# A change to a kernel

A Trainium2 kernel in raw Bass. Each change is traced through the code before it is run; then its result is given, and at the end why.

## The inputs

From the reference program:

~~~python
D_MODEL = 2048
BATCH = 1
SEQ = 128
DEPTH = 1
DEC_BATCH = 1
DEC_SEQ = 512
PAST_LEN = 256
GRID_W = 64
N_HEADS = 16
Q_LORA = 512
KV_LORA = 256
D_NOPE = 128
D_ROPE = 64
D_V = 128
ROPE_FREQS = D_ROPE // 4
ROPE_BASE = 10000.0
Q_BLOCK = 128
GM_WIDTH = 2048
GM_GROUPS = 8
GM_GC = GM_WIDTH // GM_GROUPS
CHUNK = 128
N_EXPERTS = 16
D_FF_EXPERT = D_MODEL // 2
EC_FACTOR = 2
IN_SPLITS = (Q_LORA, KV_LORA, D_ROPE, GM_WIDTH, GM_WIDTH, D_MODEL, D_MODEL)
IN_WIDTH = sum(IN_SPLITS)
EPS = 1e-6
kernel_name = "hybrid_mla_gmlp_ec_diffusion_step"
_drawn_inputs = setup_inputs
def setup_inputs(seed: int = 0) -> dict:
    key = jax.random.key(seed)
    ks = jax.random.split(key, 32)
    f = jnp.float32
    nrm = lambda k, shape, s: jax.random.normal(k, shape, f) * s
    L, D, H = DEPTH, D_MODEL, N_HEADS
    return {
        'x_prompt': nrm(ks[0], (BATCH, SEQ, D), 1.0),
        'x_sample': nrm(ks[1], (DEC_BATCH, DEC_SEQ, D), 1.0),
        'c': nrm(ks[2], (DEC_BATCH, D), 1.0),
        'cache_ckv': nrm(ks[3], (DEC_BATCH, L, PAST_LEN, KV_LORA), 1.0),
        'cache_krope': nrm(ks[4], (DEC_BATCH, L, PAST_LEN, D_ROPE), 1.0),
        'c_ctx': nrm(ks[5], (D,), 1.0),
        'g_attn': 1.0 + nrm(ks[6], (L, D), 0.02),
        'g_ffn': 1.0 + nrm(ks[7], (L, D), 0.02),
        'w_ada': nrm(ks[8], (L, D, 6 * D), 0.5 * D ** -0.5),
        'b_ada': nrm(ks[9], (L, 6 * D), 0.02),
        'w_in': nrm(ks[10], (L, D, IN_WIDTH), D ** -0.5),
        'g_qa': 1.0 + nrm(ks[11], (L, Q_LORA), 0.02),
        'w_qb': nrm(ks[12], (L, Q_LORA, H * (D_NOPE + D_ROPE)), Q_LORA ** -0.5),
        'g_kv': 1.0 + nrm(ks[13], (L, KV_LORA), 0.02),
        'w_uk': nrm(ks[14], (L, KV_LORA, H, D_NOPE), KV_LORA ** -0.5),
        'w_uv': nrm(ks[15], (L, KV_LORA, H, D_V), KV_LORA ** -0.5),
        'w_o_mla': nrm(ks[16], (L, H * D_V, D), (H * D_V) ** -0.5),
        'g_sgu': 1.0 + nrm(ks[17], (L, GM_WIDTH), 0.02),
        'w_s': nrm(ks[18], (L, GM_GROUPS, CHUNK, CHUNK), CHUNK ** -0.5),
        'b_s': 1.0 + nrm(ks[19], (L, GM_GROUPS, CHUNK), 0.02),
        'w_o_gm': nrm(ks[20], (L, GM_WIDTH, D), GM_WIDTH ** -0.5),
        'w_out': nrm(ks[21], (L, D, D), D ** -0.5),
        'w_router': nrm(ks[22], (L, D, N_EXPERTS), D ** -0.5),
        'w_e1': nrm(ks[23], (L, N_EXPERTS, D, D_FF_EXPERT), D ** -0.5),
        'w_e3': nrm(ks[24], (L, N_EXPERTS, D, D_FF_EXPERT), D ** -0.5),
        'w_e2': nrm(ks[25], (L, N_EXPERTS, D_FF_EXPERT, D), D_FF_EXPERT ** -0.5),
        'g_final': 1.0 + nrm(ks[26], (D,), 0.02),
    }
def setup_inputs(seed=0):
    import zlib
    import numpy as np
    out = dict(_drawn_inputs(seed))
    spreads = {}
    factors = {'cache_ckv': 8.0,
     'cache_krope': 8.0,
     'g_attn': 2.893,
     'g_ffn': 8.0,
     'g_qa': 8.0,
     'w_qb': 2.703,
     'g_kv': 2.708,
     'w_uk': 3.105,
     'g_sgu': 8.0,
     'b_s': 8.0,
     'g_final': 2.896}
    for name, (base, spread) in spreads.items():
        noise = np.random.default_rng([zlib.crc32(name.encode()), seed]).standard_normal(out[name].shape)
        drawn = base * np.exp(spread * noise) if base else spread * noise
        out[name] = __import__('jax').numpy.asarray(drawn.astype(out[name].dtype))
    for name, factor in factors.items():
        out[name] = (out[name] * factor).astype(out[name].dtype)
    return out
~~~

## The kernel

This version passes the check below. Parts that the changes do not touch are left out, as marked.

~~~python
from contextlib import ExitStack
import numpy as np
import concourse.bass as bass
from concourse import mybir
ALU = mybir.AluOpType
ACT = mybir.ActivationFunctionType
AX = mybir.AxisListType
F32 = mybir.dt.float32
F32R = mybir.dt.float32r
U32 = mybir.dt.uint32
P = 128
D = 2048
KT = D // P
N_CTX, N_LAT = 128, 512
N_TOK = N_CTX + N_LAT
TT = N_TOK // P
N_PAST = 256
Q_LORA, KV_LORA, D_ROPE = 512, 256, 64
HEADS, D_NOPE, D_V = 16, 128, 128
D_Q = D_NOPE + D_ROPE
ROPE_FREQS = D_ROPE // 4
# ... lines 22 to 24 left out
EXPERTS, D_FF = 16, D // 2
CAP_LAT, CAP_CTX = 2 * N_LAT // EXPERTS, 2 * N_CTX // EXPERTS
SLOTS = CAP_LAT + CAP_CTX
NC = 512
KG = 4
PIECE = KG * NC
# ... lines 31 to 34 left out
SM_SCALE = float(D_NOPE + D_ROPE) ** -0.5
# ... lines 36 to 41 left out
        self.hi, self.split, self.used = sem(f"{name}_hi"), sem(f"{name}_split"), sem(f"{name}_used")
        self.n_stage, self.n_w = n_stage, n_w
class Map:
    def __init__(self, nc, at):
        self.nc, self.at = nc, at
    def new(self, name, shape, dtype):
        size = 4 * int(np.prod(shape[1:]))
        t = self.nc.alloc_sbuf_tensor_at(name, list(shape), dtype, offset=self.at)
        self.at += (size + 31) // 32 * 32
        assert self.at <= SBUF_TO, (name, self.at)
        return t
def phase_semaphores(ctx, nc, M):
    made = []
    ctx.callback(lambda: M.finished.append(made))
    def sem(name):
        made.append(nc.alloc_semaphore(name))
        return made[-1]
# ... lines 59 to 72 left out
def product(pe, out, x_hi, x_lo, w_hi, w_lo, first, last):
    pe.matmul(out, x_hi, w_hi, start=first, stop=False)
    pe.matmul(out, x_hi, w_lo, start=False, stop=False)
    return pe.matmul(out, x_lo, w_hi, start=False, stop=last)
def pool_wait(pool, sem, value, passed):
    pool.wait_ge(sem, value)
    pool.sem_inc(passed, 1)
def x_tile(I, t):
    return I["x_prompt"][0] if t == 0 else I["x_sample"][0, bass.ts(t - 1, P), :]
def dense_piece(pe, st, n, g, wslot, W, x_hi, x_lo, acc, acc_ready, acc_free, evacuated, width=NC):
# ... lines 83 to 99 left out
def phase_front(nc, M, I, W, O):
    m = Map(nc, M.phase_at)
    hT_at = m.at
    M.hT_hi = m.new("hT_hi", [P, KT, N_TOK], F32R)
    M.hT_lo = m.new("hT_lo", [P, KT, N_TOK], F32R)
    M.hT_end = m.at
# ... lines 106 to 115 left out
    M.qk_at = m.at
# ... lines 117 to 132 left out
    M.qaT_hi, M.qaT_lo = (m.new(f"qaT_{h}", [P, KG, N_TOK], F32R) for h in ("hi", "lo"))
    m.at = kr_at
    M.krT_hi, M.krT_lo = (m.new(f"krT_{h}", [P, N_KEY], F32R) for h in ("hi", "lo"))
# ... lines 136 to 141 left out
    m.at = kr_at + 2 * 4 * N_KEY
# ... lines 143 to 149 left out
    shift = m.new("mod_shift", [P, KG, 2, 2, 2], F32)
    st = m.new("x_stats", [P, 4, TT], F32)
# ... lines 152 to 157 left out
    M.hw_raw = Map(nc, W.at).new("hw_raw", [P, 2, HW_ALL], F32)
    first = Map(nc, M.phase_at)
    M.ckvT = first.new("ckvT", [P, 2, N_KEY], F32)
    M.ckvT_hi, M.ckvT_lo = (first.new(f"ckvT_{h}", [P, 2, N_KEY], F32R) for h in ("hi", "lo"))
    M.hw_in, M.kv_full, M.kv_in = [M.pool_sem("hw_in0"), M.pool_sem("hw_in1")], M.pool_sem("kv_full_in"), M.pool_sem("kv_in")
    N_CH = 2 + 4 * D // NC
# ... lines 164 to 170 left out
    with ExitStack() as ctx:
        sem = phase_semaphores(ctx, nc, M)
# ... lines 173 to 178 left out
        x_sq, x_var, x_std, x_inv, x_hat, x_tr, ev_act, ev_dve = (
# ... lines 180 to 192 left out
        M.front_stored = [(st_sem[t], 16 * n_stores(N_CH)) for t in range(TT)] + [(mod_out, 64 * BLOCKS)]
# ... lines 194 to 356 left out
        def _(act):
# ... lines 358 to 364 left out
            def turned(t):
# ... lines 366 to 369 left out
            def rows(g):
# ... lines 371 to 462 left out
        def _(dve):
            def scaled(t):
# ... lines 465 to 470 left out
            def turned(t):
# ... lines 472 to 776 left out
def phase_heads(nc, M, I, W):
# ... lines 778 to 789 left out
    M.x_raw_at = M.phase_at + 4 * (2 * KT + KG) * N_TOK
    M.x_raw = Map(nc, M.x_raw_at).new("xT_raw", [P, 2, KG, N_TOK], F32)
    M.proj_w_in, M.proj_x_in = [M.pool_sem(f"proj_w_in{b}") for b in range(4)], [M.pool_sem(f"proj_x_in{b}") for b in range(2)]
# ... lines 793 to 804 left out
    with ExitStack() as ctx:
        sem = phase_semaphores(ctx, nc, M)
        pair = [ctx.enter_context(nc.psum_tensor(f"h_ps{b}", [P, 2, NC], F32)) for b in range(4)]
# ... lines 808 to 814 left out
        M.o_out = o_out
# ... lines 816 to 826 left out
        def own(n):
# ... lines 828 to 832 left out
        def cols(u):
# ... lines 834 to 857 left out
        def _(act):
# ... lines 859 to 878 left out
            def exp(a, u):
# ... lines 880 to 882 left out
                act.activation(prob[u % 2][:].rearrange("p (c n) -> p c n", c=2), lat_scores(u), ACT.Exp, bias=red[:, 1, cols(u)],
                               scale=SM_SCALE, accum_out=red[:, 2, cols(u)]).then_inc(exp_ok, 1)
# ... lines 885 to 933 left out
        def _(dve):
            lo = lambda out, src, hi: dve.tensor_tensor(out, src, hi.bitcast(F32), ALU.subtract)
# ... lines 936 to 1030 left out
        def _(pe):
# ... lines 1032 to 1074 left out
            def scores(a, u):
# ... lines 1076 to 1089 left out
                rows = bass.ts(u + 1, P)
# ... lines 1091 to 1141 left out
def phase_projects(nc, M, I, W):
    m = Map(nc, M.phase_at)
    x_hi, x_lo = (m.new(f"xT_{h}", [P, KT, N_TOK], F32R) for h in ("hi", "lo"))
# ... lines 1145 to 1149 left out
    turned = Map(nc, W.hi_at + 8 * PIECE).new("m_turned", [P, 2, KG, P], F32)
    rows = Map(nc, W.lo_at + 8 * PIECE)
# ... lines 1152 to 1155 left out
    ones = m.new("ones", [P, P], F32)
    M.shift_logit = m.new("shift_logit", [P, 2, EXPERTS], F32)
    M.squares = m.new("x_squares", [P, D // NC, TT], F32)
    M.logitT = m.new("logitT", [EXPERTS, N_TOK], F32)
    res_tmp, junk, xg_T, g_row = (more[:, t, :] for t in range(4))
    shift_w = junk.rearrange("p (k r e) -> p k r e", k=KT, r=2)
    first_xg = Map(nc, M.x_raw_at).new("xg_first", [P, 2, TT, NC], F32)
# ... lines 1163 to 1173 stand in the diff
    WT = {GM: I["w_o_gm"], MLA: I["w_o_mla"], OUT: I["w_out"]}
    PER = KG * N_CH
    N_PIECES = 3 * PER
    M.ew_landed = [M.pool_sem(f"ew_landed{n}") for n in range(8)]
    with ExitStack() as ctx:
        new = phase_semaphores(ctx, nc, M)
        sem = lambda n: new(f"proj_{n}")
        ps = [ctx.enter_context(nc.psum_tensor(f"p_ps{b}", [P, NC], F32)) for b in range(8)]
        w_in, w_h, w_split, w_used = M.proj_w_in, sem("w_hi"), sem("w_split"), sem("w_used")
        x_in, x_h, x_l = M.proj_x_in, sem("x_hi"), sem("x_lo")
        acc_ready, acc_free = sem("acc_ready"), sem("acc_free")
        side_in = [M.pool_sem(f"proj_side_in{t}") for t in range(TT)]
        gate_in, stored = M.pool_sem("proj_gate_in"), [M.pool_sem(f"proj_stored{t}") for t in range(TT)]
        turn_out = [M.pool_sem(f"proj_turn_out{b}") for b in range(2)]
        res, tr, tr_ev, first_h, first_l = sem("res"), sem("tr"), sem("tr_ev"), sem("first_hi"), sem("first_lo")
        w_r_in, shift_in, ones_ok = sem("w_router_in"), sem("shift2_in"), sem("ones_ok")
# ... lines 1190 to 1195 stand in the diff
        def chunk(s, i):
            return N_CH * s + i
# ... lines 1198 to 1246 left out
        def _(pool):
# ... lines 1248 to 1265 left out
            for c in range(3 * N_CH):
                s, i = c // N_CH, c % N_CH
                for t in range(TT):
                    pool.wait_ge(res, TT * c + t + 1)
                    if s == MLA and i < N_CH - 1:
                        n = TT * i + t
                        pool.wait_ge(tr_ev, n + 1)
                        pool.dma_start(M.mT.rearrange("(j p) n -> p j n", p=P)[:, i * KG:(i + 1) * KG, bass.ts(t, P)],
                                       turned[:, n % 2]).then_inc(turn_out[n % 2], 16)
                    elif s != MLA:
                        dst = M.ma if s == GM else M.xn
                        pool.dma_start(tile(dst, t, i), side[:, t, :]).then_inc(stored[t], 16)
# ... lines 1278 to 1281 left out
                if s == OUT and i < N_CH - 1:
                    load_gate(i + 1)
# ... lines 1284 to 1299 stand in the diff
                act.wait_ge(w_in[n % 4], 16 * (n // 4 + 1))
                if n >= 2:
# ... lines 1302 to 1304 left out
                act.activation(W.hi[:, n % 2, :], stage(n), ACT.Copy).then_inc(w_h, 1)
            def x_part(s, g):
                act.wait_ge(x_in[g % 2], 16 * (x_at(s, g) // 2 + 1))
                wait_free_group(act, s, g)
                act.activation(x_hi[:, KG * g:KG * g + KG, :], x_raw[:, g % 2], ACT.Copy).then_inc(x_h, 1)
# ... lines 1310 to 1346 left out
            for n in range(KG, N_PIECES):
# ... lines 1348 to 1359 left out
                if s == OUT and r == 2:
                    last_hi()
                if s == OUT and r > KG and r % KG == 1:
                    for t in range(TT):
                        square(r // KG - 1, t)
# ... lines 1365 to 1370 stand in the diff
        @block.vector
        def _(dve):
# ... lines 1373 to 1376 left out
            def x_part(s, g):
                dve.wait_ge(x_h, x_at(s, g))
                sub(x_lo[:, KG * g:KG * g + KG, :], x_raw[:, g % 2], x_hi[:, KG * g:KG * g + KG, :]).then_inc(x_l, 1)
# ... lines 1380 to 1478 left out
        def _(pe):
# ... lines 1480 to 1511 left out
            def turn_xg(i, t):
                n = TT * i + t
                pe.wait_ge(xg_ok, n + 1)
                if i < N_CH - 1:
                    if n:
                        pe.wait_ge(xg_ev, n)
                    out = ps[5]
                else:
                    out = ps[t]
                for j in range(KG):
                    ins = pe.transpose(out[:, bass.ts(j, P)], M.xg[i][t][:, j, :], M.ident[:])
                ins.then_inc(xg_tr, 1)
            def route(i, t):
                pe.wait_ge(xg_ev, TT * i + t + 1)
                if i and t < 2:
                    pe.wait_ge(logit_sum, 2 * i - 1 + t)
                if i == 0 and t < 2:
                    pe.wait_ge(shift_ok, 1)
                x = wide(xg_T) if i < N_CH - 1 else by_j(last_T, t)
                out = ps[7][0:EXPERTS, bass.ts(t - 1, P)] if t else ps[6][0:EXPERTS, 0:P]
                for j in range(KG):
                    ins = pe.matmul(out, w_r[:, KG * i + j, :], x[:, j, :], start=(j == 0), stop=(j == KG - 1))
                ins.then_inc(logit, 1)
# ... lines 1535 to 1540 left out
            for n in range(N_PIECES):
# ... lines 1542 to 1544 left out
                for t in range(TT):
# ... lines 1546 to 1548 left out
                    if i >= 0 and g == 2:
                        if t:
                            route(i, t - 1)
# ... lines 1552 to 1563 stand in the diff
    N0 = 2 * PB
# ... lines 1565 to 1576 stand in the diff
    hT_hi, hT_lo = (m.new(f"hiddenT_{h}", [P, HK, SLOTS], F32R) for h in ("hi", "lo"))
    y = m.new("expert_y", [SLOTS, D], F32)
    assert m.at <= M.phase_at + X_END
    m = Map(nc, M.phase_at + X_END + X_END // 4)
    more_stage = [m.new(f"w_stage{n}", [P, PIECE], F32) for n in range(4, 7)]
    m = Map(nc, M.x_raw_at)
# ... lines 1583 to 1587 left out
    rows = m.new("rows", [SLOTS, EXPERTS], U32)
# ... lines 1589 to 1591 left out
    st = m.new("r_stats", [P, 4, TT], F32)
    sm = m.new("r_softmax", [P, 4, TT], F32)
# ... lines 1594 to 1596 left out
    hT_raw = Map(nc, m.at).new("hiddenT_raw", [P, HK, SLOTS], F32)
    affT = m.new("r_affT", [EXPERTS, N_TOK], F32)
    val = m.new("r_val", [EXPERTS, SLOTS], F32)
    idx = m.new("r_idx", [EXPERTS, SLOTS], U32)
# ... lines 1601 to 1613 stand in the diff
    TXG = ((0, 6), (6, 12), (12, 16))
    with ExitStack() as ctx:
        sem = phase_semaphores(ctx, nc, M)
        pair = [ctx.enter_context(nc.psum_tensor(f"e_ps{b}", [P, 2, NC], F32)) for b in range(4)]
        s = Stream(sem, "ew", NS, NW, M.ew_landed)
        gathered, scattered = M.pool_sem("gathered"), M.pool_sem("scattered")
# ... lines 1620 to 1629 stand in the diff
        l_x, l_sq, l_sum, l_var, l_std, l_inv, l_ok, l_warm, l_half, l_raw = (sem(f"last_{n}") for n in ("x", "sq", "sum", "var", "std", "inv", "ok", "warm", "half", "raw"))
        clear_finished(nc, M)
# ... lines 1632 to 1635 left out
        def _(sp):
            def load(n, slot, src):
                load_piece(sp, s, n, slot, stage(slot), src)
            def first(e, n, j0):
                for which in range(2):
                    for q in range(PB):
                        load(n + PB * which + q, (j0 + PB * which + q) % NS, E13[which][e, q])
            def last(e, n, j0):
# ... lines 1644 to 1654 stand in the diff
                load(PB + q, q, E13[1][0, q])
            with sp.Fori(0, EXPERTS - 2) as i:
                first(i + 1, NP * i + N0, 0)
                last(i, NP * i + N0 + 2 * PB, 2 * PB)
            n0 = NP * (LAST - 1) + N0
            for q in range(PB):
                load(n0 + q, q, E13[0][LAST, q])
            sp.dma_start(g_final[:], I["g_final"].rearrange("(a n) -> a n", a=1).to_broadcast((P, D))).then_inc(g_in, 16)
            last(LAST - 1, n0 + PB, 0)
            for q in range(PB):
                load(n0 + 2 * PB + q, q, E13[1][LAST, q])
            last(LAST, n0 + 3 * PB, 0)
        @block.gpsimd
        def _(pool):
            pool.sem_inc(y_free, 1)
            pool.sem_inc(x_tr, 3)
# ... lines 1671 to 1679 stand in the diff
                pool_wait(pool, idx_s, 2 * e + 2, passed)
                pool_wait(pool, y_ev, 2 * e + 3, passed)
# ... lines 1682 to 1698 stand in the diff
            scatter(LAST - 1)
            def load_x(t):
                for h in range(2):
                    pool.dma_start(f_x[t % N_F][h][:], M.xn[bass.ts(t, P), bass.ts(h, D // 2)]).then_inc(f_in[t % N_F], 16)
            pool.tensor_copy(cur_s[:], rows[:, LAST:LAST + 1]).then_inc(idx_s, 1)
# ... lines 1704 to 1710 stand in the diff
                    pool_wait(pool, s.used, NW + NP * (LAST - 1) + N0 + 3 * PB, passed)
                if t == 4:
                    pool_wait(pool, h_tr, LAST + 2, passed)
                load_x(t)
            for t in range(TT):
                pool.wait_ge(f_ok, 2 * t + 2)
                dst = O["y_prompt"][0] if t == 0 else O["y_sample"][0, bass.ts(t - 1, P), :]
                for h in range(2):
                    pool.dma_start(dst[:, bass.ts(h, D // 2)], f_x[t][h][:]).then_inc(f_out[t], 16)
            pool.wait_ge(rows_y_ok, 2)
# ... lines 1721 to 1735 stand in the diff
                slot = j % NS
                uses = j // NS + 1 if i is None else N0 // NS + NP // NS * i + j // NS + 1
                w = j % NW if i is None else (N0 + j) % NW
                piece_hi(act, s, n, slot, uses, W.hi[:, w, :], stage(slot))
            def rows_hi(e, g):
                act.wait_ge(x_tr, 3 * e + g + 4)
                dst, src = turned_rows(e, g, True)
                act.activation(dst, src, ACT.Copy).then_inc(x_hi, 1)
            def silu(e):
                act.wait_ge(s.used, NW + PB if isinstance(e, int) and e == 0 else NW + N0 + NP * (e - 1) + PB)
# ... lines 1746 to 1750 left out
            def body(i, rows=True):
                n0 = NP * i + N0
                for j in range(NP):
                    hi(n0 + j + LEAD, j + LEAD, i)
                    if j == 7:
                        silu(i + 1)
                    if j == 8:
                        hidden_hi(i)
                    if j == 16 and rows:
                        rows_hi(i + 2, 0)
# ... lines 1761 to 1784 stand in the diff
            for j in range(N0):
# ... lines 1786 to 1793 stand in the diff
                act.wait_ge(h_tr, LAST + 1 + c)
                act.activation(hT_hi[:, c * HK // 2:(c + 1) * HK // 2, :], pair[3][:, c, 0:HK // 2 * SLOTS].rearrange("p (k n) -> p k n", n=SLOTS),
                               ACT.Copy).then_inc(h_hi, 1)
            def f_squares(t):
                act.wait_ge(f_in[t % N_F], 32 * (t // N_F + 1))
                for h in range(2):
                    if t + h:
                        act.wait_ge(f_sq, 2 * t + h)
                    else:
                        act.wait_ge(sil_ok, EXPERTS)
# ... lines 1804 to 1816 left out
            n0 = NP * (LAST - 1) + N0
# ... lines 1818 to 1842 left out
            act.activation(rst[:, 3:4], rst[:, 2:3], ACT.Sqrt).then_inc(l_std, 1)
        @block.vector
        def _(dve):
            dve.sem_inc(s.split, NS)
            sub = lambda out, src, part: dve.tensor_tensor(out, src, part.bitcast(F32), ALU.subtract)
            def lo(n, j, i):
                slot = j % NS
                w = j % NW if i is None else (N0 + j) % NW
                piece_lo(dve, s, n, W.lo[:, w, :], stage(slot), W.hi[:, w, :])
            def rows_lo(e, g):
# ... lines 1853 to 1858 stand in the diff
                dve.tensor_tensor(hid[:].rearrange("p (c n) -> p c n", c=2), pair[1][0:SLOTS, :, :],
                                  sil[:].rearrange("p (c n) -> p c n", c=2), ALU.mult).then_inc(hid_ok, 1)
# ... lines 1861 to 1864 left out
            def out(e, c, n_end):
                dve.wait_ge(s.used, NW + n_end)
# ... lines 1867 to 1870 left out
                dve.scalar_tensor_tensor(half(y), pair[2 + c][0:SLOTS, :, :], cur_gate[:], half(gate2), ALU.mult, ALU.mult).then_inc(y_ev, 1)
            def body(i, rows=True):
                n0 = NP * i + N0
                for j in range(NP):
# ... lines 1875 to 1880 stand in the diff
                        rows_lo(i + 2, 0)
                        rows_lo(i + 2, 1)
                    if j == 19:
                        out(i, 0, n0 + 2 * PB + 4)
                    if j == 20 and rows:
                        rows_lo(i + 2, 2)
                    if j == 23:
                        out(i, 1, n0 + 2 * PB + 8)
            half = lambda i: M.squares[:, 2 * i:2 * i + 2, :]
            dve.tensor_tensor(half(0), half(0), half(1), ALU.add).then_inc(sum2, 1)
            dve.wait_ge(sum2, 1)
            dve.tensor_tensor(st[:, 0, :], M.squares[:, 0, :], M.squares[:, 1, :], ALU.add).then_inc(sum2, 1)
            dve.wait_ge(sum2, 2)
            dve.tensor_scalar(st[:, 1, :], st[:, 0, :], 1.0 / D, EPS, ALU.mult, ALU.add).then_inc(var, 1)
            dve.wait_ge(std, 1)
            dve.reciprocal(st[:, 3, :], st[:, 2, :]).then_inc(inv, 1)
            dve.wait_ge(inv, 1)
            dve.wait_ge(log_tr, 1)
            for t in range(TT):
                dve.scalar_tensor_tensor(logits[:, t, :], pair[1][:, 0, bass.ts(t, EXPERTS)], st[:, 3, t:t + 1], M.shift_logit[:, min(t, 1), :],
                                         ALU.mult, ALU.add).then_inc(log_ok, 1)
            dve.wait_ge(log_ok, TT)
# ... lines 1903 to 1908 stand in the diff
                dve.wait_ge(ex_inv, t + 1)
                dve.tensor_scalar(aff[:, t, :], aff[:, t, :], sm[:, 3, t:t + 1], None, ALU.mult).then_inc(aff_ok, 1)
# ... lines 1911 to 1914 left out
            rounds = [(0, N_LAT, 8 * r) for r in range(CAP_LAT // 8)] + [(N_LAT, N_TOK, CAP_LAT + 8 * r) for r in range(CAP_CTX // 8)]
# ... lines 1916 to 1927 left out
            dve.tensor_scalar(idx_f[:, 0:CAP_LAT], idx_f[:, 0:CAP_LAT], float(N_CTX), None, ALU.add).then_inc(picks, 1)
            dve.wait_ge(pick_tr, 1)
            dve.tensor_copy(rows[:], pair[3][0:SLOTS, 0, EXPERTS:2 * EXPERTS]).then_inc(pick_ok, 1)
# ... lines 1931 to 1946 stand in the diff
                dve.wait_ge(f_sq, 2 * t + 2)
                dve.tensor_tensor(fst[:, 2, t:t + 1], fst[:, 0, t:t + 1], fst[:, 1, t:t + 1], ALU.add).then_inc(f_sum, 1)
                dve.wait_ge(f_sum, t + 1)
                dve.tensor_scalar(fst[:, 2, t:t + 1], fst[:, 2, t:t + 1], 1.0 / D, EPS, ALU.mult, ALU.add).then_inc(f_var, 1)
# ... lines 1951 to 1974 left out
            n0 = NP * (LAST - 1) + N0
# ... lines 1976 to 2002 left out
            dve.tensor_scalar(rst[:, 2:3], rst[:, 2:3], 1.0 / D, EPS, ALU.mult, ALU.add).then_inc(l_var, 1)
# ... lines 2004 to 2006 left out
            for h in range(2):
                c = bass.ts(h, D // 2)
                dve.scalar_tensor_tensor(xg[:, c], xg[:, c], rst[:, 4:5], g_final[0:SLOTS, c], ALU.mult, ALU.mult).then_inc(l_ok, 1)
        @block.tensor
        def _(pe):
# ... lines 2012 to 2034 stand in the diff
                pe.wait_ge(y_ev, 2 * e + 1)
                for k in range(HK):
                    ins = pe.transpose(pair[3][:, k // (HK // 2), bass.ts(k % (HK // 2), SLOTS)], hid[:, bass.ts(k, P)], M.ident[0:SLOTS, 0:SLOTS])
                ins.then_inc(h_tr, 1)
            def last_up(n, w):
                pe.wait_ge(s.split, n + 1 + NS)
                for c in range(2):
                    for j in range(2):
                        k = KT - 2 + j
                        cols = slice(j * D_FF + c * NC, j * D_FF + (c + 1) * NC)
# ... lines 2045 to 2052 left out
            def down(e, n, c, q, w):
# ... lines 2054 to 2056 left out
                for j in range(2):
                    k = 2 * q + j
                    for cc in range(2):
                        cols = slice(j * D // 2 + cc * NC, j * D // 2 + (cc + 1) * NC)
                        ins = product(pe, pair[2 + c][0:SLOTS, cc, :], hT_hi[:, k, :], hT_lo[:, k, :], W.hi[:, w, cols], W.lo[:, w, cols], k == 0, k == HK - 1)
                ins.then_inc(s.used, 1)
            def down_plain(c, q, j):
                pe.wait_ge(s.landed[j % NS], 16 * (N0 // NS + NP // NS * (LAST - 1) + j // NS + 1))
                for jj in range(2):
                    k = 2 * q + jj
                    for cc in range(2):
# ... lines 2068 to 2082 stand in the diff
                        down(i, n0 + j, c, q, (N0 + j) % NW)
                        if j == 16 and rows:
                            turn_rows(i + 2, 0)
                            turn_rows(i + 2, 1)
                        if j == 20 and rows:
                            turn_rows(i + 2, 2)
# ... lines 2089 to 2091 left out
            for t in range(TT):
                pe.wait_ge(aff_ok, t + 1)
                out = pair[2][0:EXPERTS, 0, bass.ts(t - 1, P)] if t else pair[2][0:EXPERTS, 1, 0:P]
                pe.transpose(out, aff[:, t, :], M.ident[:]).then_inc(aff_tr, 1)
            pe.wait_ge(picks, 1)
            pe.transpose(pair[3][0:SLOTS, 0, 0:EXPERTS], val[:], M.ident[0:EXPERTS, 0:EXPERTS])
            pe.transpose(pair[3][0:SLOTS, 0, EXPERTS:2 * EXPERTS], idx_f[:], M.ident[0:EXPERTS, 0:EXPERTS])
# ... lines 2099 to 2112 stand in the diff
            pe.wait_ge(sil_ok, LAST)
            for q in range(PB):
                up(n0 + q, q, (N0 + q) % NW, pair[0])
# ... lines 2116 to 2138 left out
def rope_angles():
    t = np.arange(N_LAT)
    inv = 1.0 / (10000.0 ** (np.arange(ROPE_FREQS, dtype=np.float32) / ROPE_FREQS))
    inv = inv.astype(np.float32)
    return np.stack([(t // 64).astype(np.float32)[:, None] * inv, (t % 64).astype(np.float32)[:, None] * inv], 1)
def constants():
# ... lines 2145 to 2150 left out
    turned = np.roll(sin.reshape(N_TOK, 2, D_ROPE // 2), 1, 1).reshape(N_TOK, D_ROPE)
# ... lines 2152 to 2155 left out
def build(nc, I, O, phases=99):
    outer = ExitStack()
    M, W = Names(), Names()
    M.finished = []
    M.pool_sem = lambda name: outer.enter_context(nc.semaphore(name))
    keep = Map(nc, SBUF_FROM)
    M.ident = keep.new("ident", [P, P], F32)
    M.c_st = keep.new("c_st", [P, KT, 32], F32)
    W.at = keep.at
    W.stage = keep.new("w_stage", [P, 4, PIECE], F32)
    W.hi_at = keep.at
    W.hi = keep.new("w_hi", [P, 3, PIECE], F32R)
    W.lo_at = keep.at
    W.lo = keep.new("w_lo", [P, 3, PIECE], F32R)
    M.phase_at = keep.at
    dram = lambda name, shape: nc.dram_tensor(name, shape, F32, kind="Internal").ap()
    M.mod = dram("mod", [2, 6 * D])
    M.acts = dram("acts", [N_TOK, 4 * D])
    M.oaT = dram("oaT", [D, N_TOK])
# ... lines 2175 to 2181 stand in the diff
    M.kvT_hi_d, M.kvT_lo_d = (rounded(f"kvT_{h}_d", [P, 3, N_KEY]) for h in ("hi", "lo"))
    M.ckvT_d = dram("ckvT_d", [P, 2, N_TOK])
# ... lines 2184 to 2202 left out
def front_inputs(c, c_ctx, g_attn, w_ada, b_ada):
    w = w_ada[0].reshape(P, KT, 6 * D)
    first = w[:, :, 0:2 * D].reshape(P, A1, 2, 2, KG, 2, 2, P)
    first = first.transpose(4, 1, 0, 2, 3, 5, 6, 7).reshape(KG, A1, P, PIECE)
# ... lines 2207 to 2210 left out
    cols = np.concatenate([cs, by_tile(b[0:D]), by_tile(b[D:2 * D]), by_tile(g)], 1)
# ... lines 2212 to 2227 left out
def kernel(**inputs):
# ... lines 2229 to 2231 left out
    arrays, I, O = {}, {}, {}
    front = {n: np.asarray(inputs[n]) for n in ("c", "c_ctx", "g_attn", "w_ada", "b_ada")}
    mix = {n: np.asarray(inputs[n]) for n in ("cache_ckv", "cache_krope", "w_s", "b_s")}
    own = {n: np.asarray(inputs[n]) for n in ("w_qb", "w_uk", "w_uv")}
# ... lines 2236 to 2244 left out
        I[name] = nc.dram_tensor(f"in_{name}", a.shape, mybir.dt.from_np(a.dtype), kind="ExternalInput").ap()
# ... lines 2246 to 2250 left out
~~~

## The check

Each version is built for the chip and then run in the instruction-level simulator with its race detector on. The run must end, and the outputs must be finite and agree with the reference within bounds. A version can fail by a data race, a semaphore race, a deadlock, NaN or inf, wrong values, a read of memory that it has not written, or a refusal by the build. The simulator fills memory that was never written with NaN and refuses most reads of bytes that still belong to an earlier tile. The race detector takes semaphore waits and drains, with what follows from them, as order. Queue order serves between TensorE's matmuls and transposes, except in the row-tile case below; on another engine it does not order a compute instruction's write after an earlier compute instruction's read, whatever the distance. It also counts as data races, when nothing orders them, two engines on one PSUM bank and 32-partition quadrant, reads included; two matmuls from different row tiles of one tiling mode into one bank and quadrant; and two Pool instructions in which different Q7 cores both read or both write the same 16 partitions, the cores being counted from each operand's start partition. A wait on an engine's compute instruction covers its earlier compute instructions. Most reads of SBUF or PSUM bytes last written under another tensor's name are refused, padding included.

## Change 1, to the kernel above

~~~diff
--- before.py
+++ after.py
@@ -1163,11 +1163,11 @@
     third_xg = Map(nc, W.hi_at + 8 * PIECE).new("xg_third", [P, 4, NC], F32)
     wide = lambda t: t.rearrange("p (j n) -> p j n", j=KG)
     last_T = Map(nc, M.phase_at).new("xg_last_T", [P, KG, N_TOK], F32)
-    last_xg = Map(nc, M.phase_at + 4 * KT * N_TOK).new("xg_last", [P, KG, N_TOK], F32)
+    last_xg = Map(nc, M.phase_at + 4 * KT * N_TOK).new("xg_last", [P, TT, NC], F32)
     by_j = lambda x, t: x[:, :, bass.ts(t, P)]
     M.xg = [[wide(first_xg[:, i, t, :]) for t in range(TT)] for i in range(2)]
     M.xg.append([wide(third_xg[:, t, :] if t < 4 else more[:, t, :]) for t in range(TT)])
-    M.xg.append([by_j(last_xg, t) for t in range(TT)])
+    M.xg.append([wide(last_xg[:, t, :]) for t in range(TT)])
     N_CH = D // NC
     GM, MLA, OUT = range(3)
     XT = {GM: M.obT, MLA: M.oaT, OUT: M.mT}
@@ -1190,6 +1190,7 @@
         gain_in, gain_ok, xg_ok, sq_ok = M.pool_sem("proj_gain_in"), sem("gain2_ok"), sem("xg_ok"), sem("sq_ok")
         xg_tr, xg_ev, logit, logit_sum = sem("xg_tr"), sem("xg_ev"), sem("logit"), sem("logit_sum")
         shift_mul, shift_sum, shift_ok = sem("shift_mul"), sem("shift_sum"), sem("shift_ok")
+        M.xn_stored, M.h2_stored = stored, [M.pool_sem(f"proj_h2_stored{i}") for i in range(D // NC)]
         clear_finished(nc, M)
         block = ctx.enter_context(nc.Block(no_gpsimd_drain=True))
         stage = lambda n: W.stage[:, n % 4, :]
@@ -1284,16 +1285,18 @@
                     pool.wait_ge(xg_ok, TT * i + TT)
                     load_gain(i + 1)
                 for t in range(TT):
-                    if s == OUT:
-                        pool.wait_ge(sq_ok, TT * i + t + 1)
                     if c + 1 < 3 * N_CH:
+                        if s == OUT:
+                            pool.wait_ge(sq_ok, TT * i + t + 1)
                         if s == MLA and i == 0:
                             pool.wait_ge(stored[t], 16 * N_CH)
                         if s != MLA:
                             pool.wait_ge(stored[t], 16 * (c + 1 if s == GM else c + 1 - N_CH))
                         load((c + 1) // N_CH, (c + 1) % N_CH, t)
-            for t in range(TT):
-                pool.wait_ge(stored[t], 16 * 2 * N_CH)
+                if s == OUT:
+                    for t in range(TT):
+                        pool.wait_ge(xg_ok, TT * i + t + 1)
+                        pool.dma_start(M.h2[bass.ts(t, P), bass.ts(i, NC)].rearrange("p (j n) -> p j n", j=KG), M.xg[i][t]).then_inc(M.h2_stored[i], 16)
         @block.scalar
         def _(act):
             def weights(n):
@@ -1365,6 +1368,7 @@
                 if s == OUT and r > KG and r % KG == 3:
                     for t in range(TT):
                         xg_turned(r // KG - 1, t)
+            act.activation(ones[:, 0:1], M.ident[:, 0:1], ACT.Sqrt)
             for t in range(TT):
                 square(N_CH - 1, t)
                 xg_turned(N_CH - 1, t)
@@ -1552,12 +1556,15 @@
                         turn_xg(i, t)
                     if i >= 0 and g == 3 and t == 0:
                         route(i, TT - 1)
+                    if n == N_PIECES - 1:
+                        if t >= 1:
+                            turn_xg(N_CH - 1, t - 1)
+                        if t >= 2:
+                            route(N_CH - 1, t - 2)
                 if c == chunk(OUT, 0) and g == 3:
                     sum_shift()
-            for t in range(TT):
-                turn_xg(N_CH - 1, t)
-                if t:
-                    route(N_CH - 1, t - 1)
+            turn_xg(N_CH - 1, TT - 1)
+            route(N_CH - 1, TT - 2)
             route(N_CH - 1, TT - 1)
 def phase_experts(nc, M, I, W, O):
     PB, NP = 8, 24
@@ -1565,12 +1572,11 @@
     LEAD, NS, NW = 3, 8, 3
     X_END = 4 * KT * N_TOK
     m = Map(nc, M.phase_at)
-    h_row = [m.new(f"h_row{b}", [P, D], F32) for b in range(3)]
-    shift = m.new("shift2_rows", [P, 2, D], F32)
-    assert m.at <= M.phase_at + X_END
-    m = Map(nc, M.phase_at)
-    xg = m.new("xg", [SLOTS, D], F32)
+    xg = m.new("xg", [SLOTS, D + 16], F32)
     xT_hi, xT_lo = (m.new(f"xgT_{h}", [P, KT, SLOTS], F32R) for h in ("hi", "lo"))
+    second = Map(nc, M.phase_at + X_END)
+    xT2_hi, xT2_lo = (second.new(f"xgT2_{h}", [P, KT, SLOTS], F32R) for h in ("hi", "lo"))
+    shift = Map(nc, M.x_raw_at + 4 * D).new("shift2_rows", [SLOTS, D], F32)
     sil = m.new("silu_a", [SLOTS, D_FF], F32)
     hid = m.new("hidden", [SLOTS, D_FF], F32)
     HK = D_FF // P
@@ -1601,13 +1607,14 @@
     idx_f = m.new("r_idx_f", [EXPERTS, SLOTS], F32)
     assert m.at <= M.phase_at + 2 * X_END + X_END // 4 * 3 + 4 * 4 * NC
     rows_lat, rows_ctx = m.new("rows_lat", [CAP_LAT, 1], U32), m.new("rows_ctx", [CAP_CTX, 1], U32)
+    inv_rows = m.new("r_inv_rows", [P, TT, 16], F32)
     fst, rst = m.new("f_stats", [P, 5, TT], F32), m.new("last_stats", [SLOTS, 5], F32)
     assert m.at <= M.phase_at + 2 * X_END + X_END // 4 * 3 + 6144
     g_final = Map(nc, M.phase_at + 2 * X_END + X_END // 4 * 3 + 6144).new("g_final_rows", [P, D], F32)
     f_x = [[Map(nc, M.phase_at + at).new(f"f_x{b}{h}", [P, D // 2], F32) for h, at in enumerate(ats)] for b, ats in enumerate((
         (X_END, X_END + 2 * D), (2 * X_END + X_END // 4 + 4 * D, 2 * X_END + X_END // 4 + 6 * D), (2 * X_END + X_END // 4 + 8 * D, X_END + X_END // 4 + 3 * 4 * PIECE)))]
-    f_x.append([Map(nc, M.phase_at + 4 * D + h * 4 * KT * SLOTS).new(f"f_x3{h}", [P, D // 2], F32) for h in range(2)])
-    f_x.append([Map(nc, M.phase_at + 4 * D + 2 * 4 * KT * SLOTS + h * 4 * D_FF).new(f"f_x4{h}", [P, D // 2], F32) for h in range(2)])
+    f_x.append([Map(nc, M.phase_at + 4 * (D + 16) + h * 4 * KT * SLOTS).new(f"f_x3{h}", [P, D // 2], F32) for h in range(2)])
+    f_x.append([Map(nc, M.phase_at + 4 * (D + 16) + 2 * 4 * KT * SLOTS + h * 4 * D_FF).new(f"f_x4{h}", [P, D // 2], F32) for h in range(2)])
     N_F = len(f_x)
     LAST = EXPERTS - 1
     stage = lambda slot: W.stage[:, slot, :] if slot < 4 else more_stage[slot - 4][:]
@@ -1620,10 +1627,10 @@
         idx_g, idx_s, passed, y_free, gate_in = sem("idx_g"), sem("idx_s"), sem("e_passed"), sem("y_free"), sem("gate2_in")
         x_tr, x_hi, x_lo, sil_ok, hid_ok, h_tr, h_hi, h_lo, y_ev = (
             sem(f"e_{n}") for n in ("x_tr", "x_hi", "x_lo", "sil_ok", "hid_ok", "h_tr", "h_hi", "h_lo", "y_ev"))
-        sum2, var, std, inv, scaled = (sem(f"r_{n}") for n in ("sum2", "var", "std", "inv", "scaled"))
+        sum2, var, std, inv, warm = (sem(f"r_{n}") for n in ("sum2", "var", "std", "inv", "warm"))
         log_tr, log_ok, top, neg, ex, ex_inv, aff_ok, aff_tr, aff_ev, picked, picks, pick_tr, pick_ok = (
             sem(f"r_{n}") for n in ("log_tr", "log_ok", "top", "neg", "ex", "ex_inv", "aff_ok", "aff_tr", "aff_ev", "picked", "picks", "pick_tr", "pick_ok"))
-        shift_in, h_ok, h_out = sem("r_shift_in"), sem("r_h_ok"), [M.pool_sem(f"r_h_out{b}") for b in range(3)]
+        shift_in, x_sc, inv_out = sem("r_shift_in"), sem("e_x_scaled"), M.pool_sem("r_inv_out")
         f_in, f_out, g_in = [M.pool_sem(f"f_in{b}") for b in range(N_F)], [M.pool_sem(f"f_out{b}") for b in range(N_F)], sem("f_g_in")
         f_sq, f_sum, f_var, f_std, f_inv, f_ok, rows_y_ok, last_out = (
             *(sem(f"f_{n}") for n in ("sq", "sum", "var", "std", "inv", "ok", "rows")), M.pool_sem("last_out"))
@@ -1644,11 +1651,17 @@
                 for c in range(2):
                     for q in range(PB // 2):
                         load(n + 4 * c + q, (j0 + 4 * c + q) % NS, E2[e, c, q])
-            for r in range(2):
-                sp.dma_start(shift[:, r, :], M.mod[r:r + 1, 3 * D:4 * D].to_broadcast((P, D))).then_inc(shift_in, 16)
+            sp.wait_ge(inv, 2)
+            sp.dma_start(M.h2.rearrange("(t p) n -> p t n", p=P)[:, :, D:D + 16], inv_rows[:]).then_inc(inv_out, 16)
+            for i in range(2):
+                sp.wait_ge(M.h2_stored[i], 16 * TT)
+            for a, b, r in ((0, CAP_LAT, 1), (CAP_LAT, SLOTS, 0)):
+                sp.dma_start(shift[a:b, :], M.mod[r:r + 1, 3 * D:4 * D].to_broadcast((b - a, D))).then_inc(shift_in, 16)
             for q in range(4, PB):
+                if q == PB - 1:
+                    for t in range(TT):
+                        sp.wait_ge(M.xn_stored[t], 16 * 2 * (D // NC))
                 load(q, q, E13[0][0, q])
-            sp.wait_ge(scaled, 4 * TT)
             for a, b, r in ((0, CAP_LAT, 1), (CAP_LAT, SLOTS, 0)):
                 sp.dma_start(gate2[a:b, :], M.mod[r:r + 1, 5 * D:6 * D].to_broadcast((b - a, D))).then_inc(gate_in, 16)
             for q in range(PB):
@@ -1671,9 +1684,13 @@
             def gather(e):
                 pool_wait(pool, x_tr, 3 * e + 3, passed)
                 pool.tensor_copy(cur_g[:], rows[:, bass.ds(e, 1)]).then_inc(idx_g, 1)
-                pool_wait(pool, idx_g, e + 1, passed)
+                pool_wait(pool, idx_g, e - 1, passed)
                 pool.indirect_dma_start(out=xg[:], out_offset=None, in_=M.h2,
                                         in_offset=bass.IndirectOffsetOnAxis(ap=cur_g[:, 0:1], axis=0)).then_inc(gathered, 16)
+            def gather_first(e):
+                pool_wait(pool, x_tr, 3 * e + 3, passed)
+                pool.indirect_dma_start(out=xg[:], out_offset=None, in_=M.h2,
+                                        in_offset=bass.IndirectOffsetOnAxis(ap=rows[:, e:e + 1], axis=0)).then_inc(gathered, 16)
             def scatter(e):
                 pool.tensor_copy(cur_s[:], rows[:, bass.ds(e, 1)]).then_inc(idx_s, 1)
                 pool.tensor_copy(cur_gate[:], gates[:, bass.ds(e, 1)]).then_inc(idx_s, 1)
@@ -1682,17 +1699,14 @@
                 pool.indirect_dma_start(out=M.xn, out_offset=bass.IndirectOffsetOnAxis(ap=cur_s[:, 0:1], axis=0),
                                         in_=y[:], in_offset=None, compute_op=ALU.add).then_inc(scattered, 16)
                 pool_wait(pool, scattered, 16 * e + 16, y_free)
-            pool.wait_ge(shift_in, 32)
+            for i in range(D // NC):
+                pool.wait_ge(M.h2_stored[i], 16 * TT)
+            pool.wait_ge(inv_out, 16)
             for t in range(TT):
-                pool.wait_ge(scaled, 4 * t + 4)
-                pool.tensor_tensor(h_row[t % 3][:], h_row[t % 3][:], shift[:, min(t, 1), :], ALU.add).then_inc(h_ok, 1)
-                pool.wait_ge(h_ok, t + 1)
-                pool.dma_start(M.h2[bass.ts(t, P), :], h_row[t % 3][:]).then_inc(h_out[t % 3], 16)
-            for b in range(3):
-                pool.wait_ge(h_out[b], 32 if b < 2 else 16)
+                pool.wait_ge(M.xn_stored[t], 16 * 2 * (D // NC))
             pool.wait_ge(pick_ok, 2)
-            gather(0)
-            gather(1)
+            gather_first(0)
+            gather_first(1)
             with pool.Fori(0, EXPERTS - 2) as i:
                 gather(i + 2)
                 scatter(i)
@@ -1704,7 +1718,7 @@
             pool.tensor_copy(cur_gate[:], gates[:, LAST:LAST + 1]).then_inc(idx_s, 1)
             pool_wait(pool, idx_s, 2 * LAST + 2, passed)
             pool_wait(pool, x_tr, 3 * LAST + 6, passed)
-            pool.indirect_dma_start(out=xg[:], out_offset=None, in_=M.xn,
+            pool.indirect_dma_start(out=xg[:, 0:D], out_offset=None, in_=M.xn,
                                     in_offset=bass.IndirectOffsetOnAxis(ap=cur_s[:, 0:1], axis=0)).then_inc(gathered, 16)
             for t in range(TT):
                 if t == 3:
@@ -1721,15 +1735,20 @@
             pool.wait_ge(l_ok, 2)
             pool.wait_ge(f_out[0], 32)
             pool.indirect_dma_start(out=O["y_prompt"][0], out_offset=bass.IndirectOffsetOnAxis(ap=rows_ctx[:, 0:1], axis=0),
-                                    in_=xg[CAP_LAT:SLOTS, :], in_offset=None).then_inc(last_out, 16)
+                                    in_=xg[CAP_LAT:SLOTS, 0:D], in_offset=None).then_inc(last_out, 16)
             for t in range(1, TT):
                 pool.wait_ge(f_out[t], 32)
             pool.indirect_dma_start(out=O["y_sample"][0], out_offset=bass.IndirectOffsetOnAxis(ap=rows_lat[:, 0:1], axis=0),
-                                    in_=xg[0:CAP_LAT, :], in_offset=None).then_inc(last_out, 16)
+                                    in_=xg[0:CAP_LAT, 0:D], in_offset=None).then_inc(last_out, 16)
             pool.wait_ge(last_out, 32)
+        def turn_bank(e, g):
+            if isinstance(e, int) and e == 0:
+                return pair[2][:, 0, :] if g == 2 else pair[1][:, g, :]
+            return pair[0][:, g % 2, :]
         def turned_rows(e, g, hi):
             a, b = TXG[g]
-            return (xT_hi if hi else xT_lo)[:, a:b, :], pair[0][:, g % 2, 0:(b - a) * SLOTS].rearrange("p (k n) -> p k n", n=SLOTS)
+            own = (xT2_hi, xT2_lo) if isinstance(e, int) and e == 1 else (xT_hi, xT_lo)
+            return own[0 if hi else 1][:, a:b, :], turn_bank(e, g)[:, 0:(b - a) * SLOTS].rearrange("p (k n) -> p k n", n=SLOTS)
         @block.scalar
         def _(act):
             def hi(n, j, i):
@@ -1761,24 +1780,17 @@
                         rows_hi(i + 2, 1)
                     if j == 20 and rows:
                         rows_hi(i + 2, 2)
-            def scale_rows(t):
-                if t >= 3:
-                    act.wait_ge(h_out[t % 3], 16)
-                for i in range(4):
-                    act.activation(h_row[t % 3][:, bass.ts(i, NC)].rearrange("p (j n) -> p j n", j=KG), M.xg[i][t], ACT.Copy,
-                                   scale=st[:, 3, t:t + 1]).then_inc(scaled, 1)
             act.wait_ge(var, 1)
             act.activation(st[:, 2, :], st[:, 1, :], ACT.Sqrt).then_inc(std, 1)
-            act.wait_ge(inv, 1)
-            scale_rows(0)
+            act.activation(sm[:, 2, 0:1], M.ident[:, 0:1], ACT.Exp).then_inc(warm, 1)
+            act.wait_ge(warm, 1)
             act.wait_ge(neg, 1)
             for t in range(TT):
                 act.activation(aff[:, t, :], logits[:, t, :], ACT.Exp, bias=sm[:, 1, t:t + 1],
                                accum_out=sm[:, 2, t:t + 1]).then_inc(ex, 1)
-            for t in range(1, TT):
-                scale_rows(t)
-            act.wait_ge(scaled, 4 * TT)
             for j in range(LEAD):
+                if j == 2:
+                    act.wait_ge(M.h2_stored[2], 16 * TT)
                 hi(j, j, None)
             for g in range(3):
                 rows_hi(0, g)
@@ -1786,8 +1798,11 @@
                 hi(j + LEAD, j + LEAD, None)
                 if j == 7:
                     silu(0)
-            for g in range(3):
-                rows_hi(1, g)
+                if j == PB + 2:
+                    rows_hi(1, 0)
+                    rows_hi(1, 1)
+                if j == PB + 5:
+                    rows_hi(1, 2)
             with act.Fori(0, EXPERTS - 2) as i:
                 body(i)
             def last_hidden_hi(c):
@@ -1853,6 +1868,11 @@
                 dve.wait_ge(x_hi, 3 * e + g + 1)
                 dst, src = turned_rows(e, g, False)
                 sub(dst, src, turned_rows(e, g, True)[0]).then_inc(x_lo, 1)
+            def rows_scaled(e, g):
+                if g == 0:
+                    dve.wait_ge(gathered, 16 * e + 16)
+                c = slice(TXG[g][0] * P, TXG[g][1] * P)
+                dve.scalar_tensor_tensor(xg[:, c], xg[:, c], xg[:, D:D + 1], shift[:, c], ALU.mult, ALU.add).then_inc(x_sc, 1)
             def hidden(e):
                 dve.wait_ge(s.used, NW + N0 if isinstance(e, int) and e == 0 else NW + N0 + NP * (e - 1) + 2 * PB)
                 dve.wait_ge(sil_ok, e + 1)
@@ -1875,6 +1895,8 @@
                     lo(n0 + j + LEAD, j + LEAD, i)
                     if j == 8:
                         hidden_lo(i)
+                    if j in (9, 10, 11) and rows:
+                        rows_scaled(i + 2, j - 9)
                     if j == 15:
                         hidden(i + 1)
                     if j == 16 and rows:
@@ -1903,6 +1925,7 @@
             dve.tensor_reduce(sm[:, 0, :], logits[:], AX.X, ALU.max).then_inc(top, 1)
             dve.wait_ge(top, 1)
             dve.tensor_scalar(sm[:, 1, :], sm[:, 0, :], -1.0, None, ALU.mult).then_inc(neg, 1)
+            dve.tensor_copy(inv_rows[:], st[:, 3, :].rearrange("p (t n) -> p t n", n=1).to_broadcast((P, TT, 16))).then_inc(inv, 1)
             for t in range(TT):
                 dve.wait_ge(ex, t + 1)
                 dve.reciprocal(sm[:, 3, t:t + 1], sm[:, 2, t:t + 1]).then_inc(ex_inv, 1)
@@ -1931,16 +1954,25 @@
             dve.tensor_copy(gates[:], pair[3][0:SLOTS, 0, 0:EXPERTS]).then_inc(pick_ok, 1)
             dve.tensor_scalar(rows_lat[:], pair[3][0:CAP_LAT, 0, 2 * EXPERTS - 1:2 * EXPERTS], -float(N_CTX), None, ALU.add).then_inc(rows_y_ok, 1)
             dve.tensor_copy(rows_ctx[:], pair[3][0:CAP_CTX, 0, 3 * EXPERTS - 1:3 * EXPERTS]).then_inc(rows_y_ok, 1)
-            for j in range(LEAD):
-                lo(j, j, None)
+            lo(0, 0, None)
+            lo(1, 1, None)
+            dve.wait_ge(shift_in, 32)
+            for g in range(3):
+                rows_scaled(0, g)
             for g in range(3):
                 rows_lo(0, g)
+            lo(2, 2, None)
             for j in range(N0):
                 lo(j + LEAD, j + LEAD, None)
+                if j in (4, 5, 6):
+                    rows_scaled(1, j - 4)
+                if j == PB + 2:
+                    rows_lo(1, 0)
+                    rows_lo(1, 1)
+                if j == PB + 5:
+                    rows_lo(1, 2)
             hidden(0)
             dve.wait_ge(gate_in, 32)
-            for g in range(3):
-                rows_lo(1, g)
             with dve.Fori(0, EXPERTS - 2) as i:
                 body(i)
             def f_variance(t):
@@ -2012,23 +2044,23 @@
             pe.sem_inc(s.used, NW)
             pe.sem_inc(y_ev, 1)
             def turn_rows(e, g):
-                if g == 0:
-                    pe.wait_ge(gathered, 16 * e + 16)
-                    if not (isinstance(e, int) and e == 0):
-                        pe.wait_ge(sil_ok, e)
-                if g == 2:
+                pe.wait_ge(x_sc, 3 * e + g + 1)
+                first = isinstance(e, int) and e == 0
+                if g == 0 and not first:
+                    pe.wait_ge(sil_ok, e)
+                if g == 2 and not first:
                     pe.wait_ge(x_lo, 3 * e + 1)
                 a, b = TXG[g]
                 for k in range(a, b):
-                    ins = pe.transpose(pair[0][:, g % 2, bass.ts(k - a, SLOTS)], xg[:, bass.ts(k, P)], M.ident[0:SLOTS, 0:SLOTS])
+                    ins = pe.transpose(turn_bank(e, g)[:, bass.ts(k - a, SLOTS)], xg[:, bass.ts(k, P)], M.ident[0:SLOTS, 0:SLOTS])
                 ins.then_inc(x_tr, 1)
-            def up(n, q, w, out):
+            def up(n, q, w, out, t_hi=xT_hi, t_lo=xT_lo):
                 pe.wait_ge(s.split, n + 1 + NS)
                 for j in range(2):
                     k = 2 * q + j
                     for c in range(2):
                         cols = slice(j * D_FF + c * NC, j * D_FF + (c + 1) * NC)
-                        ins = product(pe, out[0:SLOTS, c, :], xT_hi[:, k, :], xT_lo[:, k, :], W.hi[:, w, cols], W.lo[:, w, cols], k == 0, k == KT - 1)
+                        ins = product(pe, out[0:SLOTS, c, :], t_hi[:, k, :], t_lo[:, k, :], W.hi[:, w, cols], W.lo[:, w, cols], k == 0, k == KT - 1)
                 ins.then_inc(s.used, 1)
             def turn_hidden(e):
                 pe.wait_ge(hid_ok, e + 1)
@@ -2068,15 +2100,15 @@
                         cols = slice(jj * D // 2 + cc * NC, jj * D // 2 + (cc + 1) * NC)
                         ins = pe.matmul(pair[2 + c][0:SLOTS, cc, :], hT_raw[:, k, :], stage(j % NS)[:, cols], start=(k == 0), stop=(k == HK - 1))
                 ins.then_inc(s.used, 1)
-            def body(i, rows=True):
+            def body(i, turned=(xT_hi, xT_lo), rows=True):
                 n0 = NP * i + N0
                 pe.wait_ge(x_lo, 3 * i + 6)
                 pe.wait_ge(sil_ok, i + 1)
                 for q in range(PB):
-                    up(n0 + q, q, (N0 + q) % NW, pair[0])
+                    up(n0 + q, q, (N0 + q) % NW, pair[0], *turned)
                 turn_hidden(i)
                 for q in range(PB):
-                    up(n0 + PB + q, q, (N0 + PB + q) % NW, pair[1])
+                    up(n0 + PB + q, q, (N0 + PB + q) % NW, pair[1], *turned)
                 for c in range(2):
                     for q in range(PB // 2):
                         j = 2 * PB + 4 * c + q
@@ -2099,14 +2131,20 @@
             pe.transpose(pair[3][0:CAP_CTX, 0, 2 * EXPERTS:3 * EXPERTS], idx_f[:, CAP_LAT:SLOTS], M.ident[0:EXPERTS, 0:EXPERTS]).then_inc(pick_tr, 1)
             for g in range(3):
                 turn_rows(0, g)
-            pe.wait_ge(x_lo, 3)
             for q in range(PB):
+                for g in range(3):
+                    if TXG[g][0] == 2 * q:
+                        pe.wait_ge(x_lo, g + 1)
                 up(q, q, q % NW, pair[0])
             for q in range(PB):
                 up(PB + q, q, (PB + q) % NW, pair[1])
-            for g in range(3):
-                turn_rows(1, g)
-            with pe.Fori(0, EXPERTS - 2) as i:
+                if q == 2:
+                    turn_rows(1, 0)
+                    turn_rows(1, 1)
+                if q == 5:
+                    turn_rows(1, 2)
+            body(0, (xT2_hi, xT2_lo))
+            with pe.Fori(1, EXPERTS - 2) as i:
                 body(i)
             n0 = NP * (LAST - 1) + N0
             pe.wait_ge(x_lo, 3 * LAST + 3)
@@ -2175,7 +2213,7 @@
     M.ma = dram("ma", [N_TOK, D])
     M.mT = dram("mT", [D, N_TOK])
     M.xn = dram("xn", [N_TOK, D])
-    M.h2 = dram("h2", [N_TOK, D])
+    M.h2 = dram("h2", [N_TOK, D + 16])
     M.obT = dram("obT", [D, N_TOK])
     rounded = lambda name, shape: nc.dram_tensor(name, shape, F32R, kind="Internal").ap()
     M.qaT_hi_d, M.qaT_lo_d = (rounded(f"qaT_{h}_d", [TT, P, KG * P]) for h in ("hi", "lo"))
~~~

### Trace

1. Hunks, in order.
- `last_xg` becomes `[P, TT, NC]`; `M.xg[3]` uses `wide`.
- New sems `M.h2_stored[0..3]`; `stored` exported as `M.xn_stored`.
- Pool (projects): `sq_ok` wait only before a reload; xg rows stored to `M.h2`; final `stored` wait dropped.
- ScalarE: Sqrt warm-up into `ones[:, 0:1]`.
- PE: last `turn_xg`/`route` moved inside the last piece.
- Experts maps: `h_row` gone, `xg` `[80, 2064]`, `xT2`, `shift` at `x_raw_at + 4*D`, `inv_rows`, `f_x` moved.
- SP: `inv_rows` DMA, shift rows, waits before slot 7.
- Pool: `gather_first`, `idx_g` count, waits; final gather and scatters cut to `0:D`.
- `turn_bank`, `turned_rows`; ScalarE, DVE and PE reorderings; `rows_scaled`; `x_sc`; peeled `body(0, ...)`; `M.h2` widened.

2. Space. `xg` takes 8256 bytes, `xT` 2x5120, `sil` and `hid` 2x4096, `hT` 2x2560, `y` 8192: 40000, and X_END is 40960. `xT2` fills X_END to X_END+10240, exactly `last_xg`; `more_stage` starts at X_END+10240. `f_x[3]` uses 4096 of each 5120. `inv_rows` adds 320 bytes under an assert whose total cannot be formed, as lines are left out.

3. Is `shift` laid over live data? It covers `x_raw_at`+8192 to +16384, that is `first_xg` parts of chunks 0 and 1. SP first waits `inv` >= 2, which DVE raises after `log_tr`, and `h2_stored[0]`, `[1]` >= 80 (five DMAs of 16). `gate2` follows on the same queue. `f_x[1]` lands there only after `x_tr` 3*LAST+6, which needs `x_sc` of expert 15. Closed.

4. Other xg parts. `third_xg` sits at `W.hi_at + 8*PIECE`, slot 2 of `W.hi`; `hi(2)` now waits `h2_stored[2]`. `xT2` over `last_xg` is first written by `rows_hi(1, 0)`, behind `x_tr`, `x_sc`, `gathered` and the Pool's waits for all four `h2_stored`. `lo(2)` is behind `gathered`. Slot 7 is loaded after `xn_stored` reaches 128 per t: 4 GM and 4 OUT stores, 8*16. Closed.

5. `M.h2`. Columns 0..2047 are written by 20 Pool DMAs behind `xg_ok` TT*i+t+1; columns 2048..2063 by SP from `inv_rows`, copied by DVE before `inv` reaches 2. `gather_first(0)` waits all four stores, `inv_out` 16 and `pick_ok` 2. No byte is gathered unwritten. The Trainium skill's DMA page says to wait for the full completion increment before a dependent DMA, and each of these does.

6. Values. Formerly h = xg*inv + shift before the gather; now `scalar_tensor_tensor(xg, xg[:, D:D+1], shift, mult, add)` after it. Slots 0..63 use row 1 and 64..79 row 0, matching `min(t,1)`. All operands start at partition 0 in SBUF, in fp32.

7. Does `idx_g` `e - 1` under-count? `gather_first` increments nothing; `gather(2)` makes `idx_g` 1 = e-1 and `gather(15)` makes 14. Correct. `xg` is overwritten after `x_tr` 3e+3: initial 3 plus three per earlier expert, so for e=1 it is 6, all turns of expert 0.

8. First expert. Turns go to `pair[1]` banks 0, 1 and `pair[2]` bank 0. DVE's logits and affinity reads there precede `x_sc` 1. PE waits `x_lo` 1, 2, 3 at q=0, 3, 6 (k=0, 6, 12), so `pair[1]` is free before `up(8)`. ScalarE and DVE reads of one bank are ordered by `x_hi`.

9. Can the new interleaving lock? ScalarE: `hi(0..2)`, then `rows_hi(0)`; DVE: `lo(0)`, `lo(1)`, scaled, `rows_lo(0)`, `lo(2)`. `hi(2)` needs no DVE result. DVE at j=4 waits `gathered` 32, needing `x_tr` 6, already reached by PE's turns. PE after `up(10)` turns (1,0) and (1,1): `sil_ok` 1 comes from `silu(0)` at j=7, which needs pieces 0..7 only, and `x_sc` 4, 5 come from j=4, 5. ScalarE `rows_hi(1,0)` at j=10 follows `hi(13)`, which needs piece 10 used: done. PE (1,2) after `up(13)` waits `x_lo` 4, given at DVE j=10. `hi(16)` at j=13 needs piece 13 used: done. No cycle.

10. Loop. In trip i, DVE j=9..11 scales expert i+2; `gather(i+2)` needs `x_tr` of expert i+1's turns, made in the trip before, and `scatter(i-1)` before it needs `y_ev` from DVE j=23 of trip i-1. PE turns at j=16 after `x_sc`. Last, i=13: expert 15. Peeled `body(0)` reads `xT2`; its `turn_rows(2, ...)` takes `pair[0]` and `turned_rows` gives `xT` for e=2, agreeing with the register-valued i+2 on ScalarE and DVE. `Fori(1, 14)` continues.

11. Warm-ups. Sqrt writes `ones[:, 0:1]` after PE's `sum_shift` read. ScalarE has by then waited on later transposes through `xg_turned`; a wait on an engine's compute instruction covers its earlier compute instructions. The Exp warm-up writes `sm[:, 2, 0:1]`, later rewritten by `accum_out`, with `warm` awaited between. Inputs are 0 and 1, so finite.

12. Early `turn_xg(3, t-1)`. It writes `ps[t-1]` while tile t of the last piece is handled; `xg_ok` implies that the accumulator was consumed. `last_T` and `last_xg` overlie k=0..3 of `x_hi` and `x_lo`, while the last piece reads k=12..15; nothing is overwritten early, since t is the inner loop.

13. Could it lock? PE in t=1 waits `xg_ok` 16, in t=2 `logit_sum` 5 through `route(3, 0)`, before tile 3's matmuls. If DVE evacuated all five tiles of chunk 11 before the first xg product, or before the logit sums of chunk 2, PE would wait for ever. `route(2, 4)` is issued at t=0, so the sums of chunk 2 can be made in time. ScalarE's tail goes tile by tile: `square(3, t)`, then `xg_turned(3, t)`. DVE's order is in lines left out, so this is neither closed nor shown as a fault.

14. Pool in projects. After chunk i it waits `xg_ok` TT*i+5, a count already awaited before `load_gain(i + 1)`; for i=3 it waits to 20 after the loads have ended. Dropping `sq_ok` on the last chunk leaves no reload to protect.

15. Weighing. No printed line gives a race, wrong count, unwritten read or illegal operand. The riskiest new access is `shift` over `first_xg`, closed by `sp.wait_ge(M.h2_stored[i], 16 * TT)` after `sp.wait_ge(inv, 2)`. The remaining doubt is DVE's unseen order in step 13, which would appear as a deadlock. The forecast is a pass.

Verdict before the run: it passes the check (chance of passing: 68 in 100).

### Result

The version passed the check. It also gave the right result on a Trainium2 chip.

## Why change 1 passed

A near version failed with a data race:

~~~text
PsumBankConflict: PSUM bank conflict (core 0): Activation READ(e_ps0) and the earlier PE WRITE(e_ps0) both use PSUM bank 0, partitions 0-31, and nothing orders them: the earlier instruction is PE instruction #10465 and engine Activation is only synchronized with PE instructions through #10464.
Prior Instruction I-18148 :  PE Matmult wait:S[ew_split]>=9 out=[dt.float32@e_ps0_set:[[1024, 80], [1, 512]]] in=[dt.float32r@w_hi_52_set:[[6144, 128], [1, 512]], dt.float32r@xgT_hi_16803_set:[[1280, 128], [1, 80]]] start_tensor_calc=True stop_tensor_calc=False tile_size=(128, 128) tile_position=(0, 0) 
[cut]
~~~

From that version to this one:

~~~diff
--- before.py
+++ after.py
@@ -1742,8 +1742,12 @@
                                     in_=xg[0:CAP_LAT, 0:D], in_offset=None).then_inc(last_out, 16)
             pool.wait_ge(last_out, 32)
+        def turn_bank(e, g):
+            if isinstance(e, int) and e == 0:
+                return pair[2][:, 0, :] if g == 2 else pair[1][:, g, :]
+            return pair[0][:, g % 2, :]
         def turned_rows(e, g, hi):
             a, b = TXG[g]
             own = (xT2_hi, xT2_lo) if isinstance(e, int) and e == 1 else (xT_hi, xT_lo)
-            return own[0 if hi else 1][:, a:b, :], pair[0][:, g % 2, 0:(b - a) * SLOTS].rearrange("p (k n) -> p k n", n=SLOTS)
+            return own[0 if hi else 1][:, a:b, :], turn_bank(e, g)[:, 0:(b - a) * SLOTS].rearrange("p (k n) -> p k n", n=SLOTS)
         @block.scalar
         def _(act):
@@ -2042,12 +2046,12 @@
             def turn_rows(e, g):
                 pe.wait_ge(x_sc, 3 * e + g + 1)
-                if g == 0:
-                    if not (isinstance(e, int) and e == 0):
-                        pe.wait_ge(sil_ok, e)
-                if g == 2:
+                first = isinstance(e, int) and e == 0
+                if g == 0 and not first:
+                    pe.wait_ge(sil_ok, e)
+                if g == 2 and not first:
                     pe.wait_ge(x_lo, 3 * e + 1)
                 a, b = TXG[g]
                 for k in range(a, b):
-                    ins = pe.transpose(pair[0][:, g % 2, bass.ts(k - a, SLOTS)], xg[:, bass.ts(k, P)], M.ident[0:SLOTS, 0:SLOTS])
+                    ins = pe.transpose(turn_bank(e, g)[:, bass.ts(k - a, SLOTS)], xg[:, bass.ts(k, P)], M.ident[0:SLOTS, 0:SLOTS])
                 ins.then_inc(x_tr, 1)
             def up(n, q, w, out, t_hi=xT_hi, t_lo=xT_lo):
~~~

The weakest place is `up(0, ...)`. It now starts after `pe.wait_ge(x_lo, g + 1)` with g = 0, where the kernel before the change waited `x_lo` 3. In the near version all three turned groups of expert 0 sat in `pair[0]`, group 2 in bank 0 (`g % 2`). So ScalarE could still be reading group 2 there when `up(0, ...)` wrote the bank.

The message fits: a Matmult waiting `ew_split` >= 9, which is n + 1 + NS for n = 0, with `xgT_hi` as the stationary operand (`product` passes `x_hi` first) and accumulation starting, into `e_ps0`. Activation was synchronized through PE #10464, the matmul is #10465. The message does not name the reading instruction, but the code leaves only `rows_hi(0, 2)`: group 1 is in bank 1, `x_lo` 1 already covers group 0, and `silu(0)` waits until pieces 0 to 7 are used.

`turn_bank` removes this: expert 0 turns into `pair[1]` banks 0 and 1 and `pair[2]` bank 0, so `up(0..7)` into `pair[0]` meets none of these reads. `x_lo` 2 and 3 are awaited at q = 3 and q = 6, and `rows_lo` waits `x_hi`, so all three groups are read before `up(8, ...)` writes `pair[1]` and `down` writes `pair[2]`. With a bank each, group 2 needs no `x_lo` 1.

The rule, two engines on one bank and quadrant, reads included, is the check's, and the Trainium skill's PSUM page states it as a chip error.

The trace in hindsight. Step 8 decided it: new banks, `x_lo` waits at q = 0, 3 and 6, `pair[1]` free before `up(8)`. It did not say that `up(0)` fills `pair[0]`, where the near version broke, nor close `pair[2]` before `down`; step 15 ranked `shift` over `first_xg` as riskiest instead.

Recounted: 40000 against 40960 bytes, `h2_stored` 80, `xn_stored` 128, `x_tr` 51 at the last gather, `idx_g` 1 to 14.

Step 8's affinity reads and step 11's `xg_turned` wait rested on left-out lines. The pass settles step 13's open doubt about deadlock, and the `inv_rows` assert of step 2.

To carry over. When one wait for all groups is split so that a consumer matmul starts after the first group, check which PSUM bank that matmul writes and whether another engine may still be reading a later group there.
